# A change to a kernel

A Trainium2 kernel in raw Bass. Each change is traced through the code before it is run; then its result is given, and at the end why.

## The inputs

From the reference program:

~~~python
D_MODEL = 1024
BATCH = 1
SEQ = 256
DEPTH = 2
N_MIXERS = 4
GROUP_WIDTH = D_MODEL // N_MIXERS
HEADS = 4
HEAD_DIM = GROUP_WIDTH // HEADS
CONV_WIDTH = 3
SGU_CHUNK = 128
GLA_KEY_DIM = HEAD_DIM // 2
GLA_GATE_RANK = 16
GLA_GATE_NORMALIZER = 16.0
LA_CHUNK = 16
D_FF = 2816
N_EXPERTS = 8
TOP_K = 2
D_FF_EXPERT = 3584
N_MOD = 6
N_DENSE_LAYERS = (DEPTH + 1) // 2
N_MOE_LAYERS = DEPTH // 2
EPS = 1e-6
PROJ_SIZES = (
    GROUP_WIDTH, GROUP_WIDTH, GROUP_WIDTH,
    GROUP_WIDTH, GROUP_WIDTH,
    HEADS * GLA_KEY_DIM, HEADS * GLA_KEY_DIM, GROUP_WIDTH,
    GLA_GATE_RANK, GROUP_WIDTH,
    GROUP_WIDTH, GROUP_WIDTH, GROUP_WIDTH, GROUP_WIDTH,
)
IN_PROJ_WIDTH = sum(PROJ_SIZES)
N_HEADS = 16
HEAD_DIM_2 = D_MODEL // N_HEADS
HD = N_HEADS * HEAD_DIM_2
ROT_DIM = HEAD_DIM_2 // 4
ROPE_THETA = 500000.0
Q_BLOCK = 128
N_KV_GROUPS = 2
HEADS_PER_GROUP = N_HEADS // N_KV_GROUPS
CMP_LEN = 32
CMP_STRIDE = 16
CMP_HIDDEN = 256
SLC_LEN = 64
SLC_TOPK = 16
WIN = 512
def setup_inputs(seed=0):
    out = dict(first_inputs(seed))
    for name, value in second_inputs(seed + 1).items():
        if name != "x":
            out[name + "_2"] = value
    return out
def setup_inputs(seed=0):
    import zlib
    import numpy as np
    out = dict(_drawn_inputs(seed))
    spreads = {}
    factors = {'norm_ffn_g': 3.015,
     'sgu_norm_g': 8.0,
     'sgu_b': 8.0,
     'gla_b_gate': 5.515,
     'gla_norm_g': 7.513,
     'hgrn_lower_bounds': 3.35,
     'hgrn_norm_g': 8.0,
     'a_norm_2': 4.768,
     'a_b_f_2': 2.891,
     'a_q_gain_2': 8.0,
     'a_k_gain_2': 7.142,
     'kv_norm_2': 8.0,
     'kc_pe_2': 22.148,
     'vc_pe_2': 63.003,
     'kc_gain_2': 8.0,
     'ks_gain_2': 8.0,
     'kw_gain_2': 8.0,
     'b_norm_2': 8.0,
     'b_b_gate_2': 46.884,
     'b_q_gain_2': 8.0,
     'f_norm_2': 2.698,
     'f_conv_b_2': 5.654}
    for name, (base, spread) in spreads.items():
        noise = np.random.default_rng([zlib.crc32(name.encode()), seed]).standard_normal(out[name].shape)
        drawn = base * np.exp(spread * noise) if base else spread * noise
        out[name] = jnp.asarray(drawn.astype(out[name].dtype))
    for name, factor in factors.items():
        out[name] = (out[name] * factor).astype(out[name].dtype)
    return out
~~~

## The kernel

This version passes the check below. Parts that the changes do not touch are left out, as marked.

~~~python
from contextlib import ExitStack
import numpy as np
import concourse.bass as bass
from concourse import mybir
F32 = mybir.dt.float32
I32 = mybir.dt.int32
ALU = mybir.AluOpType
ACT = mybir.ActivationFunctionType
AX = mybir.AxisListType.X
P = 128
T = 256
NT = T // P
D = 1024
KD = D // P
# ... lines 15 to 17 left out
SETW = 3072
NSLOT = 7
# ... lines 20 to 22 left out
N_EXP = 8
# ... lines 24 to 27 left out
NH = 16
AUG = HD + 2
GRP = 2
# ... lines 31 to 39 left out
def _columns():
    at, out = 0, {}
# ... lines 42 to 52 left out
def _rows():
    at, out = 0, {}
    for name, n in [("og", 2 * 512), ("qk_g", 2 * HD), ("kc_g", HD), ("ks_g", HD), ("kw_g", HD),
                    ("bq_g", HD), ("b_bg", 48), ("inv", 8)]:
        out[name] = (at, n)
        at += n
    return out, at
ROW, NROW = _rows()
ADA_SETS = 2 * KD
IN_SETS = 8
# ... lines 63 to 68 stand in the diff
CMP_SETS = 3
BQ_SETS = 3
# ... lines 71 to 77 stand in the diff
def head_at(h):
    return (0, h, 32) if h < 4 else (1 + (h - 4) // 2, (h - 4) % 2, HD)
class Track:
    def __init__(self, eng, sems, own):
        self.e, self.sems, self.own = eng, sems, own
        self.made, self.seen = {}, {}
        self.units = 0
        self.full = 0
    def wait(self, event, n=1):
        self.seen[event] = self.seen.get(event, 0) + n
        self.e.wait_ge(self.sems(event), self.seen[event])
    def count_on(self, ins, event):
        self.made[event] = self.made.get(event, 0) + 1
        ins.then_inc(self.sems(event), 1)
    def done(self, ins, event=None):
        event = event or self.own
        self.count_on(ins, event)
        self.e.wait_ge(self.sems(event), self.made[event])
def program(nc, ins, out, upto=99):
    ctx = ExitStack()
    with ctx:
        def sb(name, shape, dt=F32):
            return ctx.enter_context(nc.sbuf_tensor(name, shape, dt))
        sem_of = {}
        def sems(name):
            if name not in sem_of:
                sem_of[name] = ctx.enter_context(nc.semaphore(name))
            return sem_of[name]
        ring = sb("ring", [P, NSLOT, SETW])
        x = sb("x", [P, NT, D])
        h_t = sb("h_t", [P, 2 * NH * AUG])[:, :]
        ym_t = sb("ym_t", [P, 2 * NH * AUG])[:, :]
        h_aug, y_aug = h_t, ym_t
        h_t = h_t[:, 0:KD * T].rearrange("p (k t) -> p k t", k=KD)
        ym_t = ym_t[:, 0:KD * T].rearrange("p (k t) -> p k t", k=KD)
        yacc_b = sb("yacc", [P, NT * D])[:, :]
        yacc = yacc_b.rearrange("p (a d) -> p a d", a=NT)
        proj = sb("proj", [P, 6144])[:, :]
        gate = sb("gate", [P, 2, D])
        scr = sb("scr", [P, 9400])[:, :]
# ... lines 118 to 121 left out
        ident = sb("ident", [P, P])
        cneg = sb("cneg", [P, P])
# ... lines 124 to 136 left out
        def stat(n, dt=F32):
            at_st[0] += n
            v = st[:, at_st[0] - n:at_st[0]]
            return v if dt == F32 else v.bitcast(dt)
        ssq, ms, rt, rstd = (stat(64) for _ in range(4))
        csil = stat(KD)
        amod = [stat(KD) for _ in range(2)]
        bmod = [stat(KD) for _ in range(2)]
        lb, oml = stat(2), stat(2)
        lbt = stat(8)
        comb = stat(NT * N_EXP).rearrange("p (a e) -> p a e", a=NT)
        lg = stat(NT * N_EXP)
        top8 = stat(NT * 8)
        idx8 = stat(NT * 8, mybir.dt.uint32)
        idxf = stat(NT * 8)
        gap2 = stat(NT * 2)
        nmx = stat(12).rearrange("p (b n) -> p b n", b=3)
        sms = stat(12).rearrange("p (b n) -> p b n", b=3)
        rgs = stat(12).rearrange("p (b n) -> p b n", b=3)
        bnst, mv = stat(12), stat(4)
        ones1 = stat(1)
        posi, posf = stat(3, I32), stat(3)
        pev = stat(1)
        assert at_st[0] <= 512
        ones = sb("ones", [P, P])
        iota8 = sb("iota8", [P, N_EXP])
        pf = proj[:, 0:FMB * T].rearrange("p (b t) -> p b t", b=FMB)
        pt = proj[:, FMB * T:FMB * T + NT * TMW].rearrange("p (a n) -> p a n", a=NT)
        adac = proj[:, 0:SETW]
        o8 = proj[:, 0:1024].rearrange("p (a n) -> p a n", a=NT)
        vm = proj[:, 1024:2048].rearrange("p (a n) -> p a n", a=2)
        QBDN = 3 * NCH * P
        qbd = scr[:, 0:QBDN + P]
# ... lines 170 to 175 left out
        zc = yacc_b[:, 0:512].rearrange("p (b t) -> p b t", b=2)
        oc = yacc_b[:, 512:1024].rearrange("p (b t) -> p b t", b=2)
        gl = yacc_b[0:16, 1600:1856]
        sgb = proj[:, 0:1024].rearrange("p (j t) -> p j t", j=4)
# ... lines 180 to 185 stand in the diff
        o_tok = yacc
        pb = [qkv[:, 0, i * 512:(i + 1) * 512] for i in range(3)]
        ptb = [qkv[:, 1, i * 512:(i + 1) * 512] for i in range(3)]
        kvt = scr[:, 4096:5120].rearrange("p (a n) -> p a n", a=NT)
        kk_t = scr[0:HD, 5120:6144].rearrange("p (b g t) -> p b g t", b=2, g=GRP)
        xr = scr[:, 6144:7168].rearrange("p (b g t) -> p b g t", b=2, g=GRP)
        hid, hid2 = (scr[:, 7168 + 120 * i:7288 + 120 * i] for i in range(2))
# ... lines 193 to 203 left out
        bank = [ctx.enter_context(nc.psum_tensor(f"bank{i}", [P, 512], F32)) for i in range(8)]
        def slot(n):
            return ring[:, n % NSLOT, :]
        def landed(e, n, it=0, k=0):
            v = 16 * (n // NSLOT + 1)
            e.wait_ge(sems(f"landed{n % NSLOT}"), v + it if k else v)
        block = ctx.enter_context(nc.Block())
        at = {}
# ... lines 212 to 223 left out
        def _(sp):
# ... lines 225 to 227 left out
            for j in range(NSLOT):
                sp.dma_start(ring[:, j, :], w[j]).then_inc(sems(f"landed{j}"), 16)
            turns = last // NSLOT - 1
            with sp.Fori(0, turns) as i:
                for j in range(NSLOT):
                    sp.wait_ge(sems(f"free{j}"), i + 1)
                    sp.dma_start(ring[:, j, :], w[bass.ds((i + 1) * NSLOT + j, 1)].rearrange("a p n -> (a p) n")
                                 ).then_inc(sems(f"landed{j}"), 16)
            for j in range(last - NSLOT * (turns + 1)):
                sp.wait_ge(sems(f"free{j}"), turns + 1)
                sp.dma_start(ring[:, j, :], w[NSLOT * (turns + 1) + j]).then_inc(sems(f"landed{j}"), 16)
# ... lines 239 to 242 left out
        def _(pool):
# ... lines 244 to 268 left out
            for e in range(N_EXP):
                g.done(pool.memset(iota8[:, e:e + 1], float(e)))
            g.done(pool.memset(ones1, 1.0))
            g.done(pool.memset(sct[:, :, :], 0.0))
            g.count_on(pool.memset(qbd, 0.0), "consts")
            for l in range(DEPTH if upto >= 3 else 1):
# ... lines 275 to 280 stand in the diff
            mm = nc.tensor.matmul
            def take():
                if g.units >= 4:
                    pe.wait_ge(sems("evacuated"), g.units - 3)
                g.units += 1
                return bank[(g.units - 1) % 4]
            def filled(ins):
                ins.then_inc(sems("filled"), 1)
            def release(ins, n):
                ins.then_inc(sems(f"free{n % NSLOT}"), 1)
            def all_out():
                pe.wait_ge(sems("evacuated"), g.units)
            def to_features(src, tiles=KD):
                for u in range(tiles // 2):
                    b = take()
                    for k in range(2):
                        for t in range(NT):
# ... lines 298 to 306 stand in the diff
                    pe.wait_ge(sems(f"free{n % NSLOT}"), n // NSLOT + 1)
                    b = take()
                    for j in range(2 * KD):
                        last = mm(b[:, j:j + 1], adac[:, j * P:(j + 1) * P], ones[:, 0:1], start=True, stop=True)
                    filled(last)
                    for hh in range(2):
                        b = take()
# ... lines 314 to 326 left out
            def mixers(l):
# ... lines 328 to 371 left out
                for t in range(NT):
                    for blk in range(3):
                        b = take()
                        hs, kd = heads(blk)
# ... lines 376 to 427 left out
            def ffn_group(n0, s0, g0, nsteps, dn, ds_, dg):
                def hidden(j):
                    n = n0 + j
                    pe.wait_ge(sems(f"landed{n % NSLOT}"), 16 * (n // NSLOT + 1) + 16 * dn)
                    if not (isinstance(ds_, int) and s0 + j + ds_ < 3):
                        pe.wait_ge(sems("act_ready"), s0 + j - 2 + ds_)
                    b = bank[j % 4]
                    w = slot(n)[:, 0:2 * KD * P].rearrange("p (u k f) -> p u k f", u=2, k=KD)
                    for u in range(2):
                        for k in range(KD):
                            last = mm(b[:, u * T:(u + 1) * T], w[:, u, k, :], h_t[:, k, :],
                                      start=(k == 0), stop=(k == KD - 1))
                    last.then_inc(sems("hidden_full"), 1)
                def output(j):
                    n = n0 + j
                    pe.wait_ge(sems("act_ready"), s0 + j + 1 + ds_)
                    if j == 0 and not (isinstance(dg, int) and g0 + dg == 0):
                        pe.wait_ge(sems("y_out"), 4 * (g0 + dg))
                    for t in range(NT):
                        for hh in range(2):
                            last = mm(bank[4 + 2 * t + hh][:, :], actb[:, j % 4, t * P:(t + 1) * P],
                                      slot(n)[:, 2 * KD * P + hh * 512:2 * KD * P + (hh + 1) * 512],
                                      start=(j == 0), stop=(j == nsteps - 1))
                    release(last, n)
                for j in range(nsteps):
                    hidden(j)
                    if j:
                        output(j - 1)
                output(nsteps - 1)
            def ffn(n0, s0, g0):
# ... lines 458 to 461 left out
                k = NSLOT * DENSE_GROUPS
                ffn_group(n0 + k, s0 + k, g0 + DENSE_GROUPS, DENSE_SETS - k, 0, 0, 0)
            def moe(n0):
                all_out()
                for t in range(NT):
                    b = take()
                    for k in range(KD):
# ... lines 469 to 478 stand in the diff
                        scores(i)
                    if 1 <= i <= units:
                        turn(i - 1)
                    if i >= 2:
                        values(i - 2)
            def forgetting():
# ... lines 485 to 512 left out
                def scores(i):
# ... lines 514 to 517 left out
                    L = P * (t + 1)
# ... lines 519 to 544 left out
            def shared_kv():
# ... lines 546 to 562 left out
                for which in range(2):
                    for m in range(2):
                        b = take()
                        for part in range(2):
                            for i in range(16):
# ... lines 568 to 571 left out
                                wt = slot(n)[:, (tile % 12) * 256 + m * P:(tile % 12) * 256 + (m + 1) * P]
# ... lines 573 to 605 left out
            def sparse():
# ... lines 607 to 628 left out
                def scores(i):
                    t, h = i // NH, i % NH
                    gg = h // (NH // GRP)
                    L = P * (t + 1)
# ... lines 633 to 636 left out
                    for kind in range(2):
                        if t:
                            mm(b[:, kind * T:kind * T + t * P], qh, kk_t[:, kind, gg, 0:t * P], start=True, stop=True)
                        dg = slice(kind * T + t * P, kind * T + L)
# ... lines 641 to 675 left out
            for l in range(DEPTH):
                if upto < (3 if l else 1):
                    break
                ada(l)
                norm_t()
                mixers(l)
# ... lines 682 to 688 stand in the diff
                    moe(at["ffn", 1])
            if upto >= 5:
                norm_t()
                forgetting()
                out_product(at["aout"])
                norm_t()
# ... lines 695 to 706 left out
        def _(dve):
            g = Track(dve, sems, "dve_step")
            v = nc.vector
            def full():
                g.full += 1
                g.units += 1
                dve.wait_ge(sems("filled"), g.full)
                return bank[(g.units - 1) % 4]
            def full_by_set(n):
                g.units += 1
                dve.wait_ge(sems(f"free{n % NSLOT}"), n // NSLOT + 1)
                return bank[(g.units - 1) % 4]
            def out_of(ins):
                g.done(ins, "evacuated")
            def rstd_of(p, n, scale):
                g.done(v.tensor_scalar(ms[0:p, 0:n], ssq[0:p, 0:n], scale, EPS, ALU.mult, ALU.add), "ms_ready")
                g.wait("rt_ready")
                g.done(v.reciprocal(rstd[0:p, 0:n], rt[0:p, 0:n]))
# ... lines 725 to 734 stand in the diff
                    for k in range(2):
                        f = 2 * u + k
                        src = bk[:, k * T:(k + 1) * T]
                        if b is None:
                            i = v.tensor_scalar(h_t[:, f, :], src, a[:, f:f + 1], None, ALU.mult)
                        else:
                            i = v.tensor_scalar(h_t[:, f, :], src, a[:, f:f + 1], b[:, f:f + 1], ALU.mult, ALU.add)
                        if k:
                            out_of(i)
                        else:
                            g.done(i)
# ... lines 746 to 749 left out
            def ada(l):
                for half in range(2):
                    for k in range(KD):
# ... lines 753 to 760 left out
                        i.then_inc(sems(f"free{n % NSLOT}"), 1)
                        dve.wait_ge(sems(f"free{n % NSLOT}"), n // NSLOT + 1)
                    bk = full()
# ... lines 764 to 774 left out
            def mixers(l):
                for s in range(IN_SETS):
                    n = at["in", l] + s
                    for blk in range(3):
                        fb = 3 * s + blk
                        if fb < FMB:
                            bk = full_by_set(n) if blk == 2 else full()
                            out_of(v.tensor_copy(pf[:, fb, :], bk[:, 0:T]))
                    if 3 * s + 2 >= FMB:
                        w, lo = (P, 0) if s == 4 else (COLS, P + (s - 5) * COLS)
                        for t in range(NT):
                            bk = full_by_set(n) if t == NT - 1 else full()
# ... lines 787 to 811 left out
                bk = full()
# ... lines 813 to 849 left out
                for t in range(NT):
                    for blk in range(3):
                        hs, kd = heads(blk)
# ... lines 853 to 862 left out
                        bk = bank[g.units % 4]
# ... lines 864 to 900 left out
            def out_product(n0, gated):
                n = n0 + OUT_SETS - 1
                dve.wait_ge(sems(f"free{n % NSLOT}"), n // NSLOT + 1)
                for t in range(NT):
                    for hh in range(2):
                        hs = slice(hh * 512, (hh + 1) * 512)
                        src = bank[4 + 2 * t + hh][:, :]
                        if gated:
                            g.done(v.tensor_tensor(yacc[:, t, hs], src, gate[:, 0, hs], ALU.mult))
                            src = yacc[:, t, hs]
                        g.done(v.tensor_tensor(x[:, t, hs], x[:, t, hs], src, ALU.add),
                               "x_ready" if t == NT - 1 and hh == 1 else None)
            def ffn_group(n0, s0, g0, nsteps, dn, ds_, dg, conv=None, cf=None):
                turn = 0 if isinstance(ds_, int) else dg
                for j in range(nsteps):
                    n = n0 + j
                    if conv is not None:
                        dve.wait_ge(sems("pre_g"), conv + j + 1 + ds_)
                        bk = bank[j % 4]
                        for tap in (1, 0):
                            d = 2 - tap
                            if tap == 0:
                                dve.wait_ge(sems("tap1"), 2 * (conv + j + 1 + ds_))
                            for u, buf in ((0, cgb), (1, cvb)):
                                wk = cols[:, bass.ds(cf(tap, u, j), 1)]
                                v.scalar_tensor_tensor(
                                    out=buf[:, j % 4, d:T], in0=bk[:, u * T:(u + 1) * T - d], scalar=wk,
                                    in1=buf[:, j % 4, d:T], op0=ALU.mult, op1=ALU.add
                                ).then_inc(sems("tap1" if tap else ("cg_ready", "cv_ready")[u]), 1)
                        dve.wait_ge(sems("cv_ready"), conv + j + 1 + ds_)
                    dve.wait_ge(sems("sg_ready"), s0 + j + 1 + ds_)
                    if not (isinstance(ds_, int) and s0 + j + ds_ < 3):
                        m = n - 3
                        dve.wait_ge(sems(f"free{m % NSLOT}"), m // NSLOT + 1 + turn)
                    second = bank[j % 4][:, T:2 * T] if conv is None else cvb[:, j % 4, :]
                    v.tensor_tensor(actb[:, j % 4, :], second, sgb[:, j % 4, :], ALU.mult
# ... lines 937 to 954 stand in the diff
                if gated:
                    for t in range(NT):
                        g.done(v.tensor_tensor(yacc[:, t, :], yacc[:, t, :], gate[:, 1, :], ALU.mult))
                g.done(v.tensor_tensor(x[:, :, :], x[:, :, :], yacc, ALU.add), last_event)
            def ffn(n0, s0, g0, conv=None, l=0, gated=False, last_event="x_ready"):
                g.done(v.memset(yacc_b, 0.0))
                def cf(tap, u, j, i=0):
# ... lines 962 to 972 left out
            def moe(n0):
# ... lines 974 to 976 left out
                for t in range(NT):
                    ts_ = slice(t * N_EXP, (t + 1) * N_EXP)
                    g.done(v.max(top8[:, ts_], lg[:, ts_]))
                    g.done(v.max_index(idx8[:, ts_], top8[:, ts_], lg[:, ts_]))
                g.done(v.tensor_copy(idxf, idx8))
                for t in range(NT):
                    g.done(v.tensor_tensor(gap2[:, t:t + 1], top8[:, 8 * t + 1:8 * t + 2], top8[:, 8 * t:8 * t + 1],
                                           ALU.subtract), "gap_ready" if t else None)
                g.wait("expgap_ready")
# ... lines 986 to 1003 stand in the diff
                g.done(v.tensor_tensor(dst, dst, gain[0:p, :].unsqueeze(1).to_broadcast([p, heads_, HD]), ALU.mult))
            def forgetting():
                for s in range(IN_SETS):
                    n = at["ain"] + s
                    for t in range(NT):
                        bk = full_by_set(n) if t == NT - 1 else full()
# ... lines 1010 to 1016 left out
                bk = full()
# ... lines 1018 to 1030 left out
                for t in range(NT):
                    for which, dst in ((0, hv), (1, yv)):
                        src = qkv[:, t, which * D:(which + 1) * D].rearrange("p (h v) -> p h v", v=HD)
# ... lines 1034 to 1040 left out
                for i in range(NT * NH + 2):
# ... lines 1042 to 1046 left out
                    if 1 <= i <= NT * NH:
                        k = i - 1
                        L = P * (k // NH + 1)
# ... lines 1050 to 1085 left out
            def shared_kv():
                n = at["kv"]
                for which in range(2):
                    bk = full()
                    src = bk[0:HD, :].rearrange("p (g t) -> p g t", g=GRP)
                    g.done(v.tensor_copy(xr[0:HD, which, :, :], src))
                    out_of(v.tensor_copy(xr[HD:P, which, :, 0:T - 1], src[:, :, 1:T]))
                for t in range(NT):
                    bk = full_by_set(n) if t else full()
                    out_of(v.tensor_copy(kvt[:, t, 0:P], bk[:, 0:P]))
                for t in range(NT):
                    bk = full_by_set(n + 1) if t else full()
                    out_of(v.tensor_copy(kvt[:, t, P:P + COLS], bk[:, 0:COLS]))
                for which in range(2):
                    for m in range(2):
                        if which == 1 and m == 1:
                            bk = full_by_set(at["cmp"] + CMP_SETS - 1)
# ... lines 1103 to 1140 left out
            def sparse():
                for s in range(BQ_SETS):
                    n = at["bq"] + s
                    w = COLS if s < 2 else 256
                    for t in range(NT):
                        bk = full_by_set(n) if t else full()
# ... lines 1147 to 1165 left out
                for i in range(NT * NH + 2):
                    if i < NT * NH:
# ... lines 1168 to 1170 left out
                        L = P * (t + 1)
# ... lines 1172 to 1177 left out
                    if 1 <= i <= NT * NH:
                        k = i - 1
                        L = P * (k // NH + 1)
# ... lines 1181 to 1183 left out
                    if i >= 2:
# ... lines 1185 to 1190 left out
                        bk = full()
# ... lines 1192 to 1224 left out
            for l in range(DEPTH):
# ... lines 1226 to 1228 left out
                    g.wait("csil_ready")
                ada(l)
                norm(amod[0], bmod[0])
                mixers(l)
# ... lines 1233 to 1239 stand in the diff
                    moe(at["ffn", 1])
            if upto >= 4:
                norm_stats()
                dve.wait_ge(sems("ld_final"), 16)
                for t in range(NT):
                    g.done(v.tensor_scalar(x[:, t, :], x[:, t, :], rstd[:, t:t + 1], None, ALU.mult))
# ... lines 1246 to 1257 left out
                g.done(v.tensor_copy(pev, ones1), "x_ready")
# ... lines 1259 to 1267 left out
        def _(act):
# ... lines 1269 to 1273 left out
            def norm(wait=True):
                if wait:
                    g.wait("x_ready")
                for t in range(NT):
                    g.done(a(yacc[:, t, :], x[:, t, :], ACT.Square, accum_out=ssq[:, t:t + 1]),
                           "ssq_ready" if t == NT - 1 else None)
                root(P, NT)
            def mixers(l):
# ... lines 1282 to 1291 left out
                g.done(a(ks, bmid, ACT.Exp, scale=-1.0), "exp_ready")
                g.wait("bl_ready")
                g.done(a(la, la, ACT.Exp))
                g.done(a(dec, bsum.rearrange("p b (c i) -> p b c i", i=CH)[:, :, :, CH - 1], ACT.Exp))
# ... lines 1296 to 1308 stand in the diff
                                  bias=cols[:, bass.ds(cb(u, j), 1)], scale=cols[:, bass.ds(cf(2, u, j), 1)])
# ... lines 1310 to 1316 stand in the diff
                def cb(u, j, i=0):
                    return COL["f_cb"][0] + l * 44 + 22 * u + j + i
                ffn_group(s0, NSLOT, 0, conv, cf, cb)
                with act.Fori(1, DENSE_GROUPS) as i:
                    ffn_group(s0, NSLOT, NSLOT * i, conv, lambda p, q, r: cf(p, q, r, NSLOT * i),
                              lambda q, r: cb(q, r, NSLOT * i))
# ... lines 1323 to 1325 left out
            act.dma_start(x[:, :, :], ins["x"].rearrange("b (a p) d -> p (b a) d", p=P)).then_inc(sems("ld_x"), 16)
            act.dma_start(cols[:, :], ins["cols"]).then_inc(sems("ld_cols"), 16)
            act.dma_start(rows[:, :], ins["rows"]).then_inc(sems("ld_rows"), 16)
            act.dma_start(posi, ins["pos"]).then_inc(sems("ld_pos"), 16)
            def load_layer(l):
# ... lines 1331 to 1333 left out
                act.dma_start(ws[:, :, :], ins["sgu_w"][l]).then_inc(sems(f"ld_ws{l}"), 16)
                act.dma_start(bs[:, :, :], ins["sgu_b"][l]).then_inc(sems(f"ld_ws{l}"), 16)
# ... lines 1336 to 1341 left out
            for l in range(DEPTH):
                if upto < (3 if l else 1):
                    break
                if l:
                    g.wait("x_ready")
                    load_layer(l)
                norm(wait=False)
# ... lines 1349 to 1351 left out
                g.wait("x_ready")
                if l:
                    act.dma_start(gate[:, 0, :], ins["final_g"].to_broadcast([P, D])).then_inc(sems("ld_final"), 16)
                norm(wait=False)
                if l == 0:
                    ffn(FFN_AT[0][0])
                else:
# ... lines 1359 to 1365 stand in the diff
                norm()
                g.wait("z_ready")
                g.done(a(fa, fz, ACT.Abs))
# ... lines 1369 to 1371 left out
                for i in range(NT * NH):
                    L = P * (i // NH + 1)
# ... lines 1374 to 1386 left out
            if upto >= 7:
# ... lines 1388 to 1391 left out
                for i in range(NT * NH):
                    L = P * (i // NH + 1)
# ... lines 1394 to 1469 left out
    for name, src in (("mix_g", "norm_mix_g"), ("ffn_g", "norm_ffn_g"), ("b_ada", "b_ada"), ("conv_w", "conv_w"),
                      ("sgu_g", "sgu_norm_g"), ("gla_bg", "gla_b_gate"), ("hgrn_lb", "hgrn_lower_bounds"),
                      ("a_norm", "a_norm_2"), ("kv_norm", "kv_norm_2"), ("b_norm", "b_norm_2"),
                      ("f_norm", "f_norm_2"), ("f_cw", "f_conv_w_2"), ("f_cb", "f_conv_b_2")):
# ... lines 1474 to 1522 left out
    ins = {k: nc.dram_tensor(f"in_{k}", a.shape, mybir.dt.from_np(a.dtype), kind="ExternalInput").ap()
           for k, a in arrays.items()}
# ... lines 1525 to 1528 left out
~~~

## The check

Each version is built for the chip and then run in the instruction-level simulator with its race detector on. The run must end, and the outputs must be finite and agree with the reference within bounds. A version can fail by a data race, a semaphore race, a deadlock, NaN or inf, wrong values, a read of memory that it has not written, or a refusal by the build. The simulator fills memory that was never written with NaN and refuses most reads of bytes that still belong to an earlier tile. The race detector takes semaphore waits and drains, with what follows from them, as order. Queue order serves between TensorE's matmuls and transposes, except in the row-tile case below; on another engine it does not order a compute instruction's write after an earlier compute instruction's read, whatever the distance. It also counts as data races, when nothing orders them, two engines on one PSUM bank and 32-partition quadrant, reads included; two matmuls from different row tiles of one tiling mode into one bank and quadrant; and two Pool instructions in which different Q7 cores both read or both write the same 16 partitions, the cores being counted from each operand's start partition. A wait on an engine's compute instruction covers its earlier compute instructions. Most reads of SBUF or PSUM bytes last written under another tensor's name are refused, padding included.

## Change 1, to the kernel above

~~~diff
--- before.py
+++ after.py
@@ -63,6 +63,7 @@
 OUT_SETS = 3
 DENSE_SETS = F_DENSE // P
 EXP_SETS = F_EXPERT // P
+CAP = P
 DENSE_GROUPS = DENSE_SETS // NSLOT
 QG = EXP_SETS // NSLOT
 KV_SETS = 2
@@ -71,7 +72,7 @@
 N_SETS = (DEPTH * (ADA_SETS + IN_SETS + OUT_SETS) + DENSE_SETS + N_EXP * EXP_SETS
           + IN_SETS + OUT_SETS + DENSE_SETS + KV_SETS + CMP_SETS + BQ_SETS + OUT_SETS + DENSE_SETS)
 FFN_AT = [(0, 0), (DENSE_SETS, DENSE_GROUPS + 1)]
-FFN_AT.append((FFN_AT[1][0] + N_EXP * EXP_SETS, FFN_AT[1][1] + N_EXP * QG))
+FFN_AT.append((FFN_AT[1][0] + N_EXP * EXP_SETS, FFN_AT[1][1]))
 FFN_AT.append((FFN_AT[2][0] + DENSE_SETS, FFN_AT[2][1] + DENSE_GROUPS + 1))
 def heads(blk):
     return ([0, 1, 2, 3], 32) if blk == 0 else ([2 + 2 * blk, 3 + 2 * blk], HD)
@@ -180,6 +181,19 @@
         actb = proj[:, 1024:2048].rearrange("p (j t) -> p j t", j=4)
         cgb = proj[:, 2048:3072].rearrange("p (j t) -> p j t", j=4)
         cvb = proj[:, 3072:4096].rearrange("p (j t) -> p j t", j=4)
+        xn_moe = proj[:, 4096:6144].rearrange("p (a d) -> p a d", a=NT)
+        hg = scr[:, 0:KD * CAP].rearrange("p (k s) -> p k s", k=KD)
+        pick, wpick = (scr[:, 1024 + 256 * i:1280 + 256 * i].rearrange("p (a s) -> p a s", a=NT) for i in range(2))
+        spread = scr[:, 1536:1792]
+        yg = scr[:, 1792:2816]
+        iota_s = scr[:, 2816:2944]
+        place, sel, combx, late = (scr[:, 2944 + 18 * i:2962 + 18 * i].rearrange("p (a e) -> p a e", a=NT)
+                                   for i in range(4))
+        onehot = scr[:, 3016:3024]
+        most, many = scr[:, 3024:3025], scr[:, 3025:3026].bitcast(I32)
+        counts = scr[:, 3026:3034]
+        late_w = scr[:, 4096:4096 + SETW]
+        before = scr[:, 7168:7296]
         qkv = proj.rearrange("p (a n) -> p a n", a=NT)
         q_t = scr[0:AUG, 0:4096].rearrange("p (h t) -> p h t", h=NH)
         k_t = scr[0:AUG, 4096:8192].rearrange("p (h t) -> p h t", h=NH)
@@ -275,6 +289,14 @@
                 pool.wait_ge(sems(f"ld_ws{l}"), 32)
                 g.count_on(pool.affine_select(out=ws[:, :, :], in_=ws[:, :, :], compare_op=ALU.is_ge, fill=0.0,
                                             base=0, pattern=[[0, 4], [1, P]], channel_multiplier=-1), "ws_ready")
+            if upto >= 4:
+                g.wait("many_ready")
+                with pool.If(pool.value_load(many[0:1, :], min_val=0, max_val=1)):
+                    with pool.Fori(0, N_EXP * EXP_SETS) as i:
+                        pool.wait_ge(sems("late_free"), i)
+                        pool.dma_start(late_w, ins["stream"][bass.ds(i + at["ffn", 1], 1)]
+                                       .rearrange("a p n -> (a p) n")).then_inc(sems("late_landed"), 16)
+                pool.nop()
         @block.tensor
         def _(pe):
             g = Track(pe, sems, "pe_step")
@@ -298,9 +320,9 @@
                             last = nc.tensor.transpose(b[:, (2 * k + t) * P:(2 * k + t + 1) * P],
                                                        src(t, 2 * u + k), ident[:, :])
                     filled(last)
-            def norm_t():
+            def norm_t(xn=yacc):
                 g.wait("xn_ready")
-                to_features(lambda t, k: yacc[:, t, k * P:(k + 1) * P])
+                to_features(lambda t, k: xn[:, t, k * P:(k + 1) * P])
             def ada(l):
                 for half in range(2):
                     n = at["ada", l] + KD * half + KD - 1
@@ -469,10 +491,96 @@
                         last = mm(b[:, 0:N_EXP], h_t[:, k, t * P:(t + 1) * P], col("router", k * N_EXP, N_EXP),
                                   start=(k == 0), stop=(k == KD - 1))
                     filled(last)
+                g.wait("sel_ready")
+                b = take()
+                mm(b[:, 0:8], before[:, :], sel[:, 0, 0:N_EXP], start=True, stop=True)
+                mm(b[:, 8:16], before[:, :], sel[:, 1, 0:N_EXP], start=True, stop=False)
+                mm(b[:, 8:16], ones[:, :], sel[:, 0, 0:N_EXP], start=False, stop=True)
+                for t in range(NT):
+                    mm(b[:, 16:24], ones[:, :], sel[:, t, 0:N_EXP], start=(t == 0), stop=(t == 1))
+                filled(mm(b[:, 128:256], ones[:, :], before[:, :], start=True, stop=True))
+                def gather(e1):
+                    for u in (1, 0):
+                        if u == 0 and not isinstance(e1, int):
+                            pe.wait_ge(sems("spread_out"), e1)
+                        if u == 1 and not isinstance(e1, int):
+                            pe.wait_ge(sems("scatter_out"), 2 * (e1 - 1))
+                        for k in range(4):
+                            for t in range(NT):
+                                f = 4 * u + k
+                                last = mm(bank[6 + u][:, k * CAP:(k + 1) * CAP], xn_moe[:, t, f * P:(f + 1) * P],
+                                          pick[:, t, :], start=(t == 0), stop=(t == 1))
+                        last.then_inc(sems("gather_full"), 1)
+                def group(n0, q, e):
+                    s0 = FFN_AT[1][0]
+                    def hidden(j):
+                        n = n0 + j
+                        pe.wait_ge(sems(f"landed{n % NSLOT}"), 16 * (n // NSLOT + 1) + 16 * q)
+                        pe.wait_ge(sems("act_ready"), s0 + j - 2 + NSLOT * q)
+                        if j == 0:
+                            pe.wait_ge(sems("gather_out"), 2 * e + 2)
+                        b = bank[j % 4]
+                        w = slot(n)[:, 0:2 * KD * P].rearrange("p (u k f) -> p u k f", u=2, k=KD)
+                        for u in range(2):
+                            for k in range(KD):
+                                last = mm(b[:, u * CAP:(u + 1) * CAP], w[:, u, k, :], hg[:, k, :],
+                                          start=(k == 0), stop=(k == KD - 1))
+                        last.then_inc(sems("hidden_full"), 1)
+                    def output(j):
+                        n = n0 + j
+                        pe.wait_ge(sems("act_ready"), s0 + j + 1 + NSLOT * q)
+                        if j == 0:
+                            pe.wait_ge(sems("yg_out"), 2 * q)
+                            pe.wait_ge(sems("scatter_out"), 2 * e)
+                        for hh in range(2):
+                            last = mm(bank[4 + hh][:, :], actb[:, j % 4, 0:CAP],
+                                      slot(n)[:, 2 * KD * P + hh * 512:2 * KD * P + (hh + 1) * 512],
+                                      start=(j == 0), stop=(j == NSLOT - 1))
+                        release(last, n)
+                    for j in range(NSLOT):
+                        hidden(j)
+                        if j > 1:
+                            output(j - 2)
+                    output(NSLOT - 2)
+                    output(NSLOT - 1)
                 all_out()
-                s0, g0 = FFN_AT[1]
-                with pe.Fori(0, N_EXP * QG) as i:
-                    ffn_group(n0, s0, g0, NSLOT, i, NSLOT * i, i)
+                pe.wait_ge(sems("pick_ready"), 2)
+                gather(0)
+                with pe.Fori(0, N_EXP) as e:
+                    with pe.Fori(0, QG) as i:
+                        group(n0, QG * e + i, e)
+                    pe.wait_ge(sems("pick_ready"), 4 * e + 6)
+                    for t in range(NT):
+                        last = nc.tensor.transpose(bank[6][:, t * P:(t + 1) * P], wpick[:, t, :], ident[:, :])
+                    last.then_inc(sems("spread_full"), 1)
+                    gather(e + 1)
+                    pe.wait_ge(sems("yg_out"), 2 * QG * (e + 1))
+                    for t in range(NT):
+                        if t:
+                            pe.wait_ge(sems("gather_out"), 2 * e + 4)
+                        for hh in range(2):
+                            last = mm(bank[4 + 2 * t + hh][:, :], spread[:, t * P:(t + 1) * P],
+                                      yg[:, hh * 512:(hh + 1) * 512], start=True, stop=True)
+                        last.then_inc(sems("scatter_full"), 1)
+                g.wait("many_ready")
+                with pe.If(pe.value_load(many[0:1, :], min_val=0, max_val=1)):
+                    with pe.Fori(0, N_EXP * EXP_SETS) as i:
+                        pe.wait_ge(sems("late_landed"), 16 * (i + 1))
+                        w = late_w[:, 0:2 * KD * P].rearrange("p (u k f) -> p u k f", u=2, k=KD)
+                        for u in range(2):
+                            for k in range(KD):
+                                last = mm(bank[0][:, u * T:(u + 1) * T], w[:, u, k, :], h_t[:, k, :],
+                                          start=(k == 0), stop=(k == KD - 1))
+                        last.then_inc(sems("late_hidden"), 1)
+                        pe.wait_ge(sems("late_act"), i + 1)
+                        pe.wait_ge(sems("late_out"), 4 * i)
+                        for t in range(NT):
+                            for hh in range(2):
+                                last = mm(bank[4 + 2 * t + hh][:, :], actb[:, 0, t * P:(t + 1) * P],
+                                          late_w[:, 2 * KD * P + hh * 512:2 * KD * P + (hh + 1) * 512],
+                                          start=True, stop=True)
+                        last.then_inc(sems("late_free"), 1)
+                pe.nop()
             def attention(units, scores, turn, values):
                 for i in range(units + 2):
                     if i < units:
@@ -682,7 +790,7 @@
                 out_product(at["out", l])
                 if upto < (4 if l else 2):
                     break
-                norm_t()
+                norm_t(xn_moe if l else yacc)
                 if l == 0:
                     ffn(at["ffn", 0], *FFN_AT[0])
                 else:
@@ -725,10 +833,11 @@
             def norm_stats():
                 g.wait("ssq_ready")
                 rstd_of(P, NT, 1.0 / D)
-            def norm(a, b=None):
+            def norm(a, b=None, xn=None):
+                xn = yacc if xn is None else xn
                 norm_stats()
                 for t in range(NT):
-                    g.done(v.tensor_scalar(yacc[:, t, :], x[:, t, :], rstd[:, t:t + 1], None, ALU.mult),
+                    g.done(v.tensor_scalar(xn[:, t, :], x[:, t, :], rstd[:, t:t + 1], None, ALU.mult),
                            "xn_ready" if t == NT - 1 else None)
                 for u in range(KD // 2):
                     bk = full()
@@ -937,18 +1046,13 @@
                                     ).then_inc(sems("act_ready"), 1)
                 n = n0 + nsteps - 1
                 dve.wait_ge(sems(f"free{n % NSLOT}"), n // NSLOT + 1 + turn)
-            def group_out(g0, dg, weight=None):
+            def group_out(g0, dg):
                 if not (isinstance(dg, int) and g0 + dg == 0):
                     dve.wait_ge(sems("y_out"), 4 * (g0 + dg))
                 for t in range(NT):
                     for hh in range(2):
                         hs = slice(hh * 512, (hh + 1) * 512)
-                        if weight is None:
-                            i = v.tensor_tensor(yacc[:, t, hs], bank[4 + 2 * t + hh][:, :], yacc[:, t, hs], ALU.add)
-                        else:
-                            i = v.scalar_tensor_tensor(out=yacc[:, t, hs], in0=bank[4 + 2 * t + hh][:, :],
-                                                       scalar=comb[:, t, bass.ds(weight, 1)],
-                                                       in1=yacc[:, t, hs], op0=ALU.mult, op1=ALU.add)
+                        i = v.tensor_tensor(yacc[:, t, hs], bank[4 + 2 * t + hh][:, :], yacc[:, t, hs], ALU.add)
                         i.then_inc(sems("y_out"), 1)
             def ffn_end(groups, gated, last_event="x_ready"):
                 dve.wait_ge(sems("y_out"), 4 * groups)
@@ -986,18 +1090,112 @@
                 g.done(v.tensor_scalar(gap2[:, 2:4], gap2[:, 0:2], 1.0, None, ALU.add))
                 g.done(v.reciprocal(gap2[:, 2:4], gap2[:, 2:4]))
                 g.done(v.tensor_tensor(gap2[:, 0:2], gap2[:, 0:2], gap2[:, 2:4], ALU.mult))
-                for t in range(NT):
-                    g.done(v.tensor_scalar(comb[:, t, :], iota8[:, :], idxf[:, 8 * t:8 * t + 1],
-                                           gap2[:, 2 + t:3 + t], ALU.is_equal, ALU.mult))
-                    g.done(v.tensor_scalar(top8[:, 0:8], iota8[:, :], idxf[:, 8 * t + 1:8 * t + 2],
-                                           gap2[:, t:t + 1], ALU.is_equal, ALU.mult))
-                    g.done(v.tensor_tensor(comb[:, t, :], comb[:, t, :], top8[:, 0:8], ALU.add))
+                g.done(v.memset(combx, 0.0))
+                g.done(v.memset(place, -1.0))
+                g.done(v.tensor_scalar(before, cneg[:, :], 0.0, None, ALU.is_lt))
+                for t in range(NT):
+                    for r in range(2):
+                        at_ = idxf[:, 8 * t + r:8 * t + r + 1]
+                        wt = gap2[:, 2 + t:3 + t] if r == 0 else gap2[:, t:t + 1]
+                        if r == 0:
+                            g.done(v.tensor_scalar(sel[:, t, 0:N_EXP], iota8[:, :], at_, None, ALU.is_equal))
+                            g.done(v.tensor_scalar(combx[:, t, 0:N_EXP], sel[:, t, 0:N_EXP], wt, None, ALU.mult))
+                        else:
+                            g.done(v.tensor_scalar(onehot, iota8[:, :], at_, None, ALU.is_equal))
+                            g.done(v.scalar_tensor_tensor(out=combx[:, t, 0:N_EXP], in0=onehot, scalar=wt,
+                                                          in1=combx[:, t, 0:N_EXP], op0=ALU.mult, op1=ALU.add))
+                            g.done(v.tensor_tensor(sel[:, t, 0:N_EXP], sel[:, t, 0:N_EXP], onehot, ALU.add),
+                                   "sel_ready" if t else None)
+                bk = full()
+                g.done(v.tensor_copy(iota_s, bk[:, 128:256]))
+                g.done(v.tensor_copy(counts, bk[:, 16:24]))
+                for t in range(NT):
+                    i = v.scalar_tensor_tensor(out=place[:, t, 0:N_EXP], in0=bk[:, 8 * t:8 * t + 8], scalar=1.0,
+                                               in1=sel[:, t, 0:N_EXP], op0=ALU.add, op1=ALU.mult)
+                    if t:
+                        out_of(i)
+                    else:
+                        g.done(i)
+                for t in range(NT):
+                    g.done(v.tensor_scalar(place[:, t, 0:N_EXP], place[:, t, 0:N_EXP], -1.0, None, ALU.add))
+                    g.done(v.scalar_tensor_tensor(out=late[:, t, 0:N_EXP], in0=place[:, t, 0:N_EXP],
+                                                  scalar=CAP - 0.5, in1=combx[:, t, 0:N_EXP],
+                                                  op0=ALU.is_gt, op1=ALU.mult))
+                g.done(v.tensor_reduce(most, counts, AX, ALU.max))
+                g.done(v.tensor_scalar(many, most, CAP + 0.5, None, ALU.is_gt), "many_ready")
                 g.done(v.memset(yacc_b, 0.0))
-                s0, g0 = FFN_AT[1]
-                with dve.Fori(0, N_EXP * QG) as i:
-                    ffn_group(n0, s0, g0, NSLOT, i, NSLOT * i, i)
-                    group_out(g0, i, i // QG)
-                ffn_end(g0 + N_EXP * QG, True)
+                def picks(e):
+                    for t in range(NT):
+                        v.tensor_scalar(pick[:, t, :], iota_s, place[:, t, bass.ds(e, 1)], None, ALU.is_equal
+                                        ).then_inc(sems("pick_ready"), 1)
+                def gathered():
+                    for u in (1, 0):
+                        for k in range(4):
+                            f = 4 * u + k
+                            i = v.tensor_scalar(hg[:, f, :], bank[6 + u][:, k * CAP:(k + 1) * CAP],
+                                                amod[1][:, f:f + 1], bmod[1][:, f:f + 1], ALU.mult, ALU.add)
+                            i.then_inc(sems("gather_out" if k == 3 else "gather_part"), 1)
+                def wait_gather(e):
+                    dve.wait_ge(sems("gather_full"), 2 * e + 2)
+                picks(0)
+                wait_gather(0)
+                gathered()
+                s0 = FFN_AT[1][0]
+                with dve.Fori(0, N_EXP) as e:
+                    for t in range(NT):
+                        v.tensor_scalar(wpick[:, t, :], iota_s, place[:, t, bass.ds(e, 1)],
+                                        combx[:, t, bass.ds(e, 1)], ALU.is_equal, ALU.mult
+                                        ).then_inc(sems("pick_ready"), 1)
+                    picks(e + 1)
+                    dve.wait_ge(sems("scatter_full"), 2 * e)
+                    v.memset(yg, 0.0).then_inc(sems("yg_clear"), 1)
+                    with dve.Fori(0, QG) as i:
+                        q = QG * e + i
+                        for j in range(NSLOT):
+                            dve.wait_ge(sems("sg_ready"), s0 + j + 1 + NSLOT * q)
+                            m = n0 + j - 3
+                            dve.wait_ge(sems(f"free{m % NSLOT}"), m // NSLOT + 1 + q)
+                            v.tensor_tensor(actb[:, j % 4, 0:CAP], bank[j % 4][:, CAP:2 * CAP], sgb[:, j % 4, 0:CAP],
+                                            ALU.mult).then_inc(sems("act_ready"), 1)
+                        n = n0 + NSLOT - 1
+                        dve.wait_ge(sems(f"free{n % NSLOT}"), n // NSLOT + 1 + q)
+                        dve.wait_ge(sems("yg_out"), 2 * q)
+                        dve.wait_ge(sems("yg_clear"), e + 1)
+                        for hh in range(2):
+                            hs = slice(hh * 512, (hh + 1) * 512)
+                            v.tensor_tensor(yg[:, hs], bank[4 + hh][:, :], yg[:, hs], ALU.add
+                                            ).then_inc(sems("yg_out"), 1)
+                    dve.wait_ge(sems("spread_full"), e + 1)
+                    v.tensor_copy(spread, bank[6][:, 0:NT * P]).then_inc(sems("spread_out"), 1)
+                    wait_gather(e + 1)
+                    gathered()
+                    for t in range(NT):
+                        dve.wait_ge(sems("scatter_full"), 2 * e + t + 1)
+                        for hh in range(2):
+                            hs = slice(hh * 512, (hh + 1) * 512)
+                            v.tensor_tensor(yacc[:, t, hs], bank[4 + 2 * t + hh][:, :], yacc[:, t, hs], ALU.add
+                                            ).then_inc(sems("scatter_out" if hh else "scatter_part"), 1)
+                dve.wait_ge(sems("scatter_out"), 2 * N_EXP)
+                dve.wait_ge(sems("scatter_part"), 2 * N_EXP)
+                with dve.If(dve.value_load(many[0:1, :], min_val=0, max_val=1)):
+                    with dve.Fori(0, N_EXP * EXP_SETS) as i:
+                        dve.wait_ge(sems("late_silu"), i + 1)
+                        v.tensor_tensor(actb[:, 0, :], bank[0][:, T:2 * T], sgb[:, 0, :], ALU.mult
+                                        ).then_inc(sems("late_act"), 1)
+                        dve.wait_ge(sems("late_free"), i + 1)
+                        dve.wait_ge(sems("late_out"), 4 * i)
+                        for t in range(NT):
+                            for hh in range(2):
+                                hs = slice(hh * 512, (hh + 1) * 512)
+                                v.scalar_tensor_tensor(out=yacc[:, t, hs], in0=bank[4 + 2 * t + hh][:, :],
+                                                       scalar=late[:, t, bass.ds(i // EXP_SETS, 1)],
+                                                       in1=yacc[:, t, hs], op0=ALU.mult, op1=ALU.add
+                                                       ).then_inc(sems("late_out"), 1)
+                    dve.wait_ge(sems("late_out"), 4 * N_EXP * EXP_SETS)
+                dve.nop()
+                for t in range(NT):
+                    g.done(v.tensor_tensor(yacc[:, t, :], yacc[:, t, :], gate[:, 1, :], ALU.mult))
+                g.done(v.tensor_tensor(x[:, :, :], x[:, :, :], yacc, ALU.add), "x_ready")
             def head_norm(dst, src, p, heads_, idx, gain, width):
                 r = rstd[0:p, idx:idx + heads_].unsqueeze(2).to_broadcast([p, heads_, HD])
                 g.done(v.tensor_tensor(dst, src, r, ALU.mult))
@@ -1233,7 +1431,7 @@
                 out_product(at["out", l], True)
                 if upto < (4 if l else 2):
                     break
-                norm(amod[1], bmod[1])
+                norm(amod[1], bmod[1], xn_moe if l else None)
                 if l == 0:
                     ffn(at["ffn", 0], *FFN_AT[0], gated=True)
                 else:
@@ -1296,13 +1494,13 @@
                 g.done(a(bsum, bsum, ACT.Exp), "exp2_ready")
                 g.done(a(pt[:, :, R8:R8 + 512], pt[:, :, R8:R8 + 512], ACT.Silu), "r_ready")
                 root(P, 16)
-            def ffn_group(s0, nsteps, ds_, conv=None, cf=None, cb=None):
+            def ffn_group(s0, nsteps, ds_, conv=None, cf=None, cb=None, width=T):
                 for j in range(nsteps):
                     act.wait_ge(sems("hidden_full"), s0 + j + 1 + ds_)
                     if not (isinstance(ds_, int) and s0 + j + ds_ < 3):
                         act.wait_ge(sems("act_ready"), s0 + j - 2 + ds_)
                     bk = bank[j % 4]
-                    src = bk[:, 0:T]
+                    src = bk[:, 0:width]
                     if conv is not None:
                         for u, buf in ((0, cgb), (1, cvb)):
                             i = a(buf[:, j % 4, :], bk[:, u * T:(u + 1) * T], ACT.Identity,
@@ -1310,7 +1508,7 @@
                             i.then_inc(sems("pre_g" if u else "pre_v"), 1)
                         act.wait_ge(sems("cg_ready"), conv + j + 1 + ds_)
                         src = cgb[:, j % 4, :]
-                    a(sgb[:, j % 4, :], src, ACT.Silu).then_inc(sems("sg_ready"), 1)
+                    a(sgb[:, j % 4, 0:width], src, ACT.Silu).then_inc(sems("sg_ready"), 1)
             def ffn(s0, conv=None, l=0):
                 def cf(tap, u, j, i=0):
                     return COL["f_cw"][0] + (l * 3 + tap) * 44 + 22 * u + j + i
@@ -1359,7 +1557,14 @@
                     g.wait("gap_ready")
                     g.done(a(gap2[:, 0:2], gap2[:, 0:2], ACT.Exp), "expgap_ready")
                     with act.Fori(0, N_EXP * QG) as i:
-                        ffn_group(FFN_AT[1][0], NSLOT, NSLOT * i)
+                        ffn_group(FFN_AT[1][0], NSLOT, NSLOT * i, width=CAP)
+                    g.wait("many_ready")
+                    with act.If(act.value_load(many[0:1, :], min_val=0, max_val=1)):
+                        with act.Fori(0, N_EXP * EXP_SETS) as i:
+                            act.wait_ge(sems("late_hidden"), i + 1)
+                            act.wait_ge(sems("late_act"), i)
+                            a(sgb[:, 0, :], bank[0][:, 0:T], ACT.Silu).then_inc(sems("late_silu"), 1)
+                    act.nop()
             if upto >= 4:
                 norm()
             if upto >= 5:
~~~

### Trace

1. The hunks in order.
- Constants: CAP=128; FFN_AT[2][1] no longer adds N_EXP*QG, so it touches the y_out base.
- Views: xn_moe in proj[4096:6144]; hg, pick, wpick, spread, yg, iota_s, place, sel, combx, late, onehot, most, many, counts, late_w and before in scr.
- Pool: conditional DMA into late_w, on many_ready, late_free, late_landed.
- PE: norm_t takes a source; moe gains rank matmuls, gather (banks 6, 7), group (banks 0-3 hidden, 4-5 output), transposes into bank 6, scatter (banks 4-7), and a conditional late loop.
- DVE: norm takes a destination; group_out loses its weight; moe is rewritten.
- ACT: width=CAP in the expert loop, and a conditional late loop.

2. Do the views overlap? pick is 1024:1280, wpick 1280:1536, spread 1536:1792, yg 1792:2816, iota_s 2816:2944. Four 18-wide arrays reach 3016, onehot 3024, most 3024, many 3025, counts 3026:3034. late_w is 4096:7168 (SETW 3072 = 2048 + 1024), before is 7168:7296, under 9400. In proj, cvb ends at 4096 where xn_moe begins. They are disjoint, and no allocation grows.

3. Are all bytes written before being read? `place` has 9 columns and is set to -1.0 whole; columns 0:8 are then overwritten. `combx` is zeroed whole. `picks(e + 1)` at e=7 reads column 8, which is -1, so no iota matches and pick is zero. `late` and `sel` are read only in columns 0:8. iota_s comes from ones^T·before: column j counts the partitions p<j, giving 0..127, provided cneg is negative only above the diagonal. The filling of cneg and ones is left out, but the score code puts queries on partitions, which fits that orientation.

4. Rank bank. Columns 0:8 close alone. Columns 8:16 use start=True, then start=False with the second tile's lhsT = ones on tile 0's sel; the bits set by the first matmul make it add. Columns 16:24 start, then add. The Trainium skill's page on PSUM says first_mm clears bits, not data, over the bank; every earlier group is finished by then, so the data stays. One take/filled meets one full/out_of, so the unit counts agree. All DVE reads of that bank are completed before `evacuated` rises at t=1.

5. Place values: (rank+1)*sel-1 gives the rank, or -1. Ranks of 128 and above match no iota and enter `late` with their weight. A count of exactly 128 uses 0..127, and `many` is then 0. This is consistent.

6. Stream steps. s0=22, 28 sets per expert, QG=4, seven steps per group. Hidden step S=22+j+7q waits act_ready S-2, so step S-3 is finished. At q=1, j=0, bank 0 was last used by j=4 of q=0, exactly three steps back; bank 3 is seven back. DVE's actb write waits free of m=n0+j-3 with m//7+1+q, the same three steps. With outputs delayed by two, DVE step j needs output(j-3), issued after hidden(j-1); hidden(j) needs act step j-3. No cycle forms. The last two outputs flush before the next group. ACT waits hidden_full S+1 and act_ready S-2; its count of 224 steps is unchanged, so FFN_AT[2][0] holds.

7. y_out: moe no longer increments it, and the next dense ffn starts at DENSE_GROUPS+1, what the first one left. The new base equals it.

8. pick_ready: picks(0) makes 2; each expert adds 2 (wpick) plus 2, giving 4e+6 after expert e. PE waits 2, then 4e+6. Overwriting pick for e+1 is preceded by gather_full 2e+2, from `wait_gather`. Overwriting wpick follows spread_full e. Both are closed.

9. Bank 6 and 7 traffic in expert e. hidden(0) waits gather_out 2e+2, so DVE is done reading the gather. output(0) waits scatter_out 2e, so expert e-1's scatter reads of banks 4-7 are done. The transposes then write bank 6, DVE copies it, and gather u=0 waits spread_out e+1. Gather u=1 on bank 7 runs beside the bank 6 copy, a different bank. Scatter t=0 on banks 4-5 waits yg_out 8(e+1); t=1 on banks 6-7 waits gather_out 2e+4. At e=7, gather(8) yields gather_full 18 and DVE waits 18.

10. Could PE and DVE block each other? PE issues transposes, then gather u=1, then waits spread_out, which DVE gives after spread_full. PE issues gather u=0; DVE waits gather_full 2e+4, then increments gather_out. PE's t=0 scatter does not need it, and t=1 gets it. DVE then waits scatter_full 2e+1 and 2e+2. It closes.

11. Overwrites of yg, hg and spread. `v.memset(yg, 0.0)` waits scatter_full 2e, which PE gave after yg_out 8e, so DVE's own adds are also ordered. The adds wait yg_clear e+1 and yg_out 2q. hg is rewritten after gather_full 2e+4, behind all hidden matmuls on PE. spread is rewritten after scatter_full 2e. The yacc adds of e follow scatter_out 2e through PE's output(0) and spread_full. Each DVE read-after-write thus has a semaphore chain; the Vector page says that the DRAIN does not make a read-after-write safe even on one engine.

12. Mathematics. Gather: lhsT xn_moe [token, feature], rhs pick [token, slot], giving [feature, slot]; scale and shift by amod[1], bmod[1] reproduce h_t. Empty slots carry the shift only and have zero weight. Scatter: lhsT spread [slot, token], rhs yg [slot, d], giving weighted token rows. The result is the same sum.

13. The late branch. PE's bank 0 write follows every act_ready wait. Writes to banks 4-7 at i=0 follow late_act 1, and DVE reaches it only after scatter_out 16 and scatter_part 16. late_w is refilled after late_free i. bank 0 and sgb are protected by late_act; actb by late_free i+1; yacc by late_out 4i. Totals: 4*224 at the end. `late[:, t, bass.ds(i // EXP_SETS, 1)]` divides a loop register by 28, where the earlier kernel divided by 4; whether the builder lowers that is not shown, and no printed line refuses it.

14. Operand legality. PSUM reads on DVE have one PSUM input each. `many` is fp32 compared into an int32 SBUF word, a conversion. Pool touches only SBUF and DRAM. The argument order in `tensor_reduce(most, counts, AX, ALU.max)` cannot be confirmed from the printed lines.

15. Moved reads. xn_moe is written by DVE, signalled by xn_ready, read by PE; it is next overwritten by qkv after x_ready, behind gather_full 18. yacc still receives ACT's squares; the memset on DVE comes after ssq_ready. comb loses both its writer and its reader.

16. Forecast. No fault was found on any schedule. The residual risks are the division by 28, tensor_reduce's order, and the unseen contents of ones and cneg. The riskiest new access is the gather into bank 6 after the transposes, closed by `pe.wait_ge(sems("spread_out"), e1)`. A pass is expected.

Verdict before the run: it passes the check (chance of passing: 77 in 100).

### Result

The version failed with a data race.

~~~text
RaceCondition: Single-core race (core 0)
WRITE(scr) without proper synchronization with prior op READ(scr) which is Pool_sequencer instruction #46, but this WRITE is only synchronized with Pool_sequencer instructions through #45.
Prior Instruction I-198 :  PL TensorLoad wait:S[many_ready]>=1 out=[R[Pool_tmp_load_scr_197]] in=[dt.int32@scr_set+3025:[[9400, 1], [1, 1]]] 
Current Instruction I-6427 : DVE TensorTensor wait:S[dve_step]>=270 out=[dt.float32@scr_set+2048:[[9400, 128], [1, 2048]]] in=[dt.float32@proj_set+3072:[[6144, 128], [1, 2048]], dt.float32@proj_set+3072:[[6144, 128], [1, 2048]]] op=AluOpType.mult  update:S[dve_step]++1
~~~

## Trying a fix

The message pairs Pool_sequencer instruction #46, the TensorLoad of `many` at scr column 3025, with a later DVE multiply that writes scr columns 2048 to 4095, squares of proj 3072 to 5119. The new `pool.value_load(many[0:1, :], ...)` waits `many_ready`, but nothing after it tells DVE that it has read; DVE is ordered only through #45. With the branch not taken, Pool can load arbitrarily late. PE and ACT load the word too, but their later matmuls and Square calls raise `filled` and `ssq_ready`, which DVE waits for before that write. One repair is a Pool increment after the load and a DVE wait before scr is reused. The end of `moe` serves every later use. A memset of iota8 column 0 to its existing 0.0 carries the increment, after DVE's expert comparisons.

~~~diff
--- before.py
+++ after.py
@@ -298,4 +298,5 @@
                                        .rearrange("a p n -> (a p) n")).then_inc(sems("late_landed"), 16)
                 pool.nop()
+                g.count_on(pool.memset(iota8[:, 0:1], 0.0), "many_read")
         @block.tensor
         def _(pe):
@@ -1194,4 +1195,5 @@
                     dve.wait_ge(sems("late_out"), 4 * N_EXP * EXP_SETS)
                 dve.nop()
+                g.wait("many_read")
                 for t in range(NT):
                     g.done(v.tensor_tensor(yacc[:, t, :], yacc[:, t, :], gate[:, 1, :], ALU.mult))
~~~

Pool raises `many_read` once on either branch outcome, after its load, and DVE waits for one before any later scr write. If the late loop runs, Pool leaves it after `late_free` 223, which PE gives without this wait, so no cycle forms. The memset keeps iota8's value and follows `many_ready`. One semaphore is added. The remaining risks are an unseen reader of iota8 and wrong values or a later race hidden until now; a pass is likely. Chance of passing: 86 in 100.

The patched version passed the check.

The run confirms that both hunks together close the race; neither was tested alone, and the patched version was not run on a chip. It cures the fault: DVE now waits for a Pool instruction behind the load, on either branch outcome. It gives up DVE running past the end of `moe` before Pool has loaded the flag, and adds one memset. That no left-out line reads `iota8` at that point was a guess.

## Why change 1 failed

The check's rule decides: only waits and drains, with what follows from them, order one engine's write after another's read. Before the change no flag lay in `scr`, and no printed Pool line read it. A chip could be harmed, though Pool would have to lag far behind (not run): the Trainium skill's overview calls unsynchronised access a real hazard. A stray nonzero flag could start one DMA into `late_w` and then leave Pool on `late_free` for ever.

The trace in hindsight. Step 2 is true as far as it goes but stopped short: "They are disjoint, and no allocation grows." It compared the new views with each other, but not with the later tenants of `scr`. Step 15, on moved reads, followed `xn_moe` out to `qkv` and left `many` alone, and step 14 passed Pool with "Pool touches only SBUF and DRAM". So step 16's "No fault was found on any schedule" rested on too short a search.

The assumption left unchecked was that a flag's readers end with the expert phase. The printed code shows that the word is reused: `q_t = scr[0:AUG, 0:4096]` covers column 3025 on partition 0. Listing the four loaders of `many`, and the next increment of each, would have left Pool without one. The patched version supplies just that increment and its wait.

The recounted semaphore numbers in steps 6 to 11 hold.

To carry over. When a change puts a flag that several engines load for a branch into scratch reused later, check for each loading engine, on the untaken path too, which later increment lets the next writer know that the load is over.
